# A change to a kernel

A Trainium2 kernel in raw Bass. Each change is traced through the code before it is run; then its result is given, and at the end why.

## The reference

~~~python
import jax, jax.numpy as jnp
from jax import lax
import numpy as np
D_MODEL = 1024
BATCH = 1
SEQ = 256
DEPTH = 2
N_MIXERS = 2
N_HEADS = 16
N_KV_HEADS = 4
HEAD_DIM = D_MODEL // N_HEADS
GROUP = N_HEADS // N_KV_HEADS
QKV_DIM = (N_HEADS + 2 * N_KV_HEADS) * HEAD_DIM
WINDOW = 128
BLOCK = 128
ROPE_THETA = 10000.0
CONV_WIDTH = 31
CONV_HALF = CONV_WIDTH // 2
D_FF = 3584
N_EXPERTS = 8
TOP_K = 2
LN_EPS = 1e-5
N_EVEN = (DEPTH + 1) // 2
N_ODD = DEPTH // 2
DN_ALPHA = (2 * DEPTH) ** 0.25
DN_BETA = (8 * DEPTH) ** -0.25
NEG_INF = -1e30
kernel_name = 'hybrid_swa_conformer_moe_deepnorm'
def layer_norm(x, g, b):
    xf = x.astype(jnp.float32)
    mu = jnp.mean(xf, axis=-1, keepdims=True)
    var = jnp.mean(jnp.square(xf - mu), axis=-1, keepdims=True)
    y = (xf - mu) * lax.rsqrt(var + LN_EPS) * g.astype(jnp.float32) + b.astype(jnp.float32)
    return y.astype(x.dtype)
def rope(t, cos, sin):
    tf = t.astype(jnp.float32)
    t1, t2 = jnp.split(tf, 2, axis=-1)
    rot = jnp.concatenate([-t2, t1], axis=-1)
    return (tf * cos[None, :, None, :] + rot * sin[None, :, None, :]).astype(t.dtype)
def windowed_gqa(x, w_qkv, sink, w_o):
    B, S, _ = x.shape
    nb = S // BLOCK
    qkv = x @ w_qkv
    q, k, v = jnp.split(qkv, [N_HEADS * HEAD_DIM, (N_HEADS + N_KV_HEADS) * HEAD_DIM], axis=-1)
    q = q.reshape(B, S, N_HEADS, HEAD_DIM)
    k = k.reshape(B, S, N_KV_HEADS, HEAD_DIM)
    v = v.reshape(B, S, N_KV_HEADS, HEAD_DIM)
    pos = jnp.arange(S, dtype=jnp.float32)
    inv_freq = ROPE_THETA ** (-jnp.arange(0, HEAD_DIM, 2, dtype=jnp.float32) / HEAD_DIM)
    ang = pos[:, None] * inv_freq[None, :]
    ang = jnp.concatenate([ang, ang], axis=-1)
    cos, sin = jnp.cos(ang), jnp.sin(ang)
    q = rope(q, cos, sin).reshape(B, nb, BLOCK, N_KV_HEADS, GROUP, HEAD_DIM)
    k = rope(k, cos, sin)
    def band(t):
        tp = jnp.pad(t, ((0, 0), (BLOCK, BLOCK), (0, 0), (0, 0)))
        tp = tp.reshape(B, nb + 2, BLOCK, N_KV_HEADS, HEAD_DIM)
        return jnp.concatenate([tp[:, :-2], tp[:, 1:-1], tp[:, 2:]], axis=2)
    kb, vb = band(k), band(v)
    s = jnp.einsum('bnqkgd,bnjkd->bnkgqj', q, kb).astype(jnp.float32) * (HEAD_DIM ** -0.5)
    blk = jnp.arange(nb)[:, None, None] * BLOCK
    qpos = blk + jnp.arange(BLOCK)[None, :, None]
    kpos = blk - BLOCK + jnp.arange(3 * BLOCK)[None, None, :]
    valid = (jnp.abs(kpos - qpos) <= WINDOW) & (kpos >= 0) & (kpos < S)
    s = jnp.where(valid[None, :, None, None], s, NEG_INF)
    sk = sink.astype(jnp.float32).reshape(N_KV_HEADS, GROUP)[None, None, :, :, None, None]
    m = jnp.maximum(jnp.max(s, axis=-1, keepdims=True), sk)
    p = jnp.exp(s - m)
    p = p / (jnp.sum(p, axis=-1, keepdims=True) + jnp.exp(sk - m))
    o = jnp.einsum('bnkgqj,bnjkd->bnqkgd', p.astype(vb.dtype), vb)
    return o.reshape(B, S, N_HEADS * HEAD_DIM) @ w_o
def conformer_conv(x, pw1_w, pw1_b, dw_w, dw_b, norm_g, norm_b, pw2_w, pw2_b):
    h = x @ pw1_w + pw1_b
    a, g = jnp.split(h, 2, axis=-1)
    h = a * jax.nn.sigmoid(g)
    h = lax.conv_general_dilated(
        h, dw_w[:, None, :].astype(h.dtype), window_strides=(1,),
        padding=[(CONV_HALF, CONV_HALF)],
        dimension_numbers=('NWC', 'WIO', 'NWC'),
        feature_group_count=D_MODEL) + dw_b
    h = jax.nn.silu(layer_norm(h, norm_g, norm_b))
    return h @ pw2_w + pw2_b
def swiglu(x, w_gate, w_up, w_down):
    return (jax.nn.silu(x @ w_gate) * (x @ w_up)) @ w_down
def moe_swiglu(x, router, w_gate, w_up, w_down):
    B, S, D = x.shape
    xt = x.reshape(B * S, D)
    logits = (xt @ router).astype(jnp.float32)
    top_v, top_i = lax.top_k(logits, TOP_K)
    gates = jax.nn.softmax(top_v, axis=-1)
    combine = jnp.sum(jax.nn.one_hot(top_i, N_EXPERTS, dtype=jnp.float32) * gates[..., None], axis=1)
    y = jnp.zeros((B * S, D), jnp.float32)
    for e in range(N_EXPERTS):
        y = y + combine[:, e:e + 1] * swiglu(xt, w_gate[e], w_up[e], w_down[e]).astype(jnp.float32)
    return y.astype(x.dtype).reshape(B, S, D)
def setup_inputs(seed: int = 0) -> dict:
    key = jax.random.key(seed)
    ks = jax.random.split(key, 24)
    f32 = jnp.float32
    def nrm(k, shape, scale):
        return jax.random.normal(k, shape, f32) * scale
    d_in = D_MODEL ** -0.5
    w_qk = nrm(ks[1], (N_EVEN, D_MODEL, (N_HEADS + N_KV_HEADS) * HEAD_DIM), d_in)
    w_v = nrm(ks[2], (N_EVEN, D_MODEL, N_KV_HEADS * HEAD_DIM), d_in * DN_BETA)
    return {
        'x': jax.random.normal(ks[0], (BATCH, SEQ, D_MODEL), f32),
        'attn_w_qkv': jnp.concatenate([w_qk, w_v], axis=-1),
        'attn_sink': nrm(ks[3], (N_EVEN, N_HEADS), 0.5),
        'attn_w_o': nrm(ks[4], (N_EVEN, N_HEADS * HEAD_DIM, D_MODEL), d_in * DN_BETA),
        'conv_pw1_w': nrm(ks[5], (N_ODD, D_MODEL, 2 * D_MODEL), d_in),
        'conv_pw1_b': nrm(ks[6], (N_ODD, 2 * D_MODEL), 0.02),
        'conv_dw_w': nrm(ks[7], (N_ODD, CONV_WIDTH, D_MODEL), CONV_WIDTH ** -0.5),
        'conv_dw_b': nrm(ks[8], (N_ODD, D_MODEL), 0.02),
        'conv_norm_g': 1.0 + nrm(ks[9], (N_ODD, D_MODEL), 0.02),
        'conv_norm_b': nrm(ks[10], (N_ODD, D_MODEL), 0.02),
        'conv_pw2_w': nrm(ks[11], (N_ODD, D_MODEL, D_MODEL), d_in * DN_BETA),
        'conv_pw2_b': nrm(ks[12], (N_ODD, D_MODEL), 0.02),
        'ffn_w_gate': nrm(ks[13], (N_EVEN, D_MODEL, D_FF), d_in),
        'ffn_w_up': nrm(ks[14], (N_EVEN, D_MODEL, D_FF), d_in),
        'ffn_w_down': nrm(ks[15], (N_EVEN, D_FF, D_MODEL), D_FF ** -0.5 * DN_BETA),
        'moe_router': nrm(ks[16], (N_ODD, D_MODEL, N_EXPERTS), d_in),
        'moe_w_gate': nrm(ks[17], (N_ODD, N_EXPERTS, D_MODEL, D_FF), d_in),
        'moe_w_up': nrm(ks[18], (N_ODD, N_EXPERTS, D_MODEL, D_FF), d_in),
        'moe_w_down': nrm(ks[19], (N_ODD, N_EXPERTS, D_FF, D_MODEL), D_FF ** -0.5 * DN_BETA),
        'ln_mix_g': 1.0 + nrm(ks[20], (DEPTH, D_MODEL), 0.02),
        'ln_mix_b': nrm(ks[21], (DEPTH, D_MODEL), 0.02),
        'ln_ffn_g': 1.0 + nrm(ks[22], (DEPTH, D_MODEL), 0.02),
        'ln_ffn_b': nrm(ks[23], (DEPTH, D_MODEL), 0.02),
    }
def reference(x, attn_w_qkv, attn_sink, attn_w_o, conv_pw1_w, conv_pw1_b, conv_dw_w, conv_dw_b,
              conv_norm_g, conv_norm_b, conv_pw2_w, conv_pw2_b, ffn_w_gate, ffn_w_up, ffn_w_down,
              moe_router, moe_w_gate, moe_w_up, moe_w_down, ln_mix_g, ln_mix_b, ln_ffn_g, ln_ffn_b):
    for i in range(DEPTH):
        j = i // N_MIXERS
        if i % N_MIXERS == 0:
            mix = windowed_gqa(x, attn_w_qkv[j], attn_sink[j], attn_w_o[j])
        else:
            mix = conformer_conv(x, conv_pw1_w[j], conv_pw1_b[j], conv_dw_w[j], conv_dw_b[j],
                                 conv_norm_g[j], conv_norm_b[j], conv_pw2_w[j], conv_pw2_b[j])
        x = layer_norm(DN_ALPHA * x + mix, ln_mix_g[i], ln_mix_b[i])
        if i % 2 == 0:
            ffn = swiglu(x, ffn_w_gate[j], ffn_w_up[j], ffn_w_down[j])
        else:
            ffn = moe_swiglu(x, moe_router[j], moe_w_gate[j], moe_w_up[j], moe_w_down[j])
        x = layer_norm(DN_ALPHA * x + ffn, ln_ffn_g[i], ln_ffn_b[i])
    return x
_drawn_inputs = setup_inputs
def setup_inputs(seed=0):
    import zlib
    import numpy as np
    out = dict(_drawn_inputs(seed))
    spreads = {}
    factors = {'attn_sink': 34.743,
     'conv_pw1_b': 8.0,
     'conv_dw_b': 6.663,
     'conv_norm_g': 8.0,
     'conv_norm_b': 22.55,
     'conv_pw2_b': 2.709}
    for name, (base, spread) in spreads.items():
        noise = np.random.default_rng([zlib.crc32(name.encode()), seed]).standard_normal(out[name].shape)
        drawn = base * np.exp(spread * noise) if base else spread * noise
        out[name] = __import__('jax').numpy.asarray(drawn.astype(out[name].dtype))
    for name, factor in factors.items():
        out[name] = (out[name] * factor).astype(out[name].dtype)
    return out
~~~

## The kernel

This version passes the check below. Parts that the changes do not touch are left out, as marked.

~~~python
from contextlib import ExitStack
import concourse.bass as bass
from concourse import mybir
import numpy as np
P = 128
D = 1024
T = 256
TT = T // P
KT = D // P
HEADS, KV, HD = 16, 4, 64
PAIRS = HEADS // 2
QT = PAIRS + KV // 2
TAPS, HALF_TAPS = 31, 15
FF = 3584
FB = FF // 512
EXPERTS = 8
BANK = 512
PANEL = 2048
RAW, SPLIT = 7, 3
# ... lines 20 to 26 stand in the diff
N_FFN = N_WO + 4
N_PW1 = N_FFN + PER_FFN
N_PW2 = N_PW1 + 8
N_MOE = N_PW2 + 4
# ... lines 31 to 36 left out
def build(nc, x, attn_w_qkv, attn_sink, attn_w_o, conv_pw1_w, conv_pw1_b, conv_dw_w, conv_dw_b,
# ... lines 38 to 44 left out
    def sb(name, shape, dt=fp32, where=ctx):
        return where.enter_context(nc.sbuf_tensor(name, shape, dt))
    def sem(name):
        return ctx.enter_context(nc.semaphore(name))
    with ctx:
# ... lines 50 to 63 left out
        psum = ctx.enter_context(nc.psum_tensor("psum", [P, 8, BANK], fp32))
# ... lines 65 to 87 left out
        hT_hi = sb("hT_hi", [P, TT, 4, P], f32r)
        hT_lo = sb("hT_lo", [P, TT, 4, P], f32r)
        conv = ExitStack()
        conv_rows = sb("conv_rows", [40, P], where=conv)
        tap_rows = sb("tap_rows", [32, D], where=conv)
        conv_cols = sb("conv_cols", [P, 40], where=conv)
        taps = sb("taps", [P, KT, 32], where=conv)
        sig = sb("sig", [P, 4, T], where=conv)
        glu = sb("glu", [P, KT, T + 2 * HALF_TAPS + 2], where=conv)
        cv = sb("cv", [P, KT, T], where=conv)
        cv_sq = sb("cv_sq", [P, KT, T], where=conv)
# ... lines 99 to 104 stand in the diff
        xg_hi = sb("xg_hi", [P, KT, T], f32r)
        xg_lo = sb("xg_lo", [P, KT, T], f32r)
        ye_hi = sb("ye_hi", [P, TT, D], f32r)
        ye_lo = sb("ye_lo", [P, TT, D], f32r)
        y_acc = sb("y_acc", [P, TT, D])
        router_x = y_acc[:, :, :].rearrange("p t d -> p (t d)").rearrange("p (k t) -> p k t", k=KT)
        pick = sb("pick", [P, TT, T], f32r)
        pickT = sb("pickT", [P, TT, T], f32r)
# ... lines 113 to 119 left out
        combine = sb("combine", [P, TT, EXPERTS + 1])
# ... lines 121 to 127 left out
        lo_ready = sem("lo_ready")
        panel_used = sem("panel_used")
# ... lines 130 to 140 left out
        tile_summed = sem("tile_summed")
# ... lines 142 to 148 left out
        pT_psum, pT_act, pT_dve = sem("pT_psum"), sem("pT_act"), sem("pT_dve")
        o_psum, o_hi, o_lo = sem("o_psum"), sem("o_hi"), sem("o_lo")
        silu_done, h_ready = sem("silu_done"), sem("h_ready")
        hT_psum, hT_hi_ready, hT_lo_ready = sem("hT_psum"), sem("hT_hi_ready"), sem("hT_lo_ready")
# ... lines 153 to 159 stand in the diff
        act_out, z_hi, z_lo = sem("act_out"), sem("z_hi"), sem("z_lo")
        x_scaled = sem("x_scaled")
        logits_psum, gate_arg_ready, gate_exp_ready = sem("logits_psum"), sem("gate_arg_ready"), sem("gate_exp_ready")
# ... lines 163 to 166 left out
        xg_psum, xg_hi_ready, xg_lo_ready = sem("xg_psum"), sem("xg_hi_ready"), sem("xg_lo_ready")
        ye_hi_ready, ye_lo_ready = sem("ye_hi_ready"), sem("ye_lo_ready")
        pickT_psum, pickT_ready = sem("pickT_psum"), sem("pickT_ready")
        scattered, y_added = sem("scattered"), sem("y_added")
# ... lines 171 to 190 left out
        def ffn_panels():
            for j in range(FB):
# ... lines 193 to 195 left out
                if j:
                    for half in range(2):
                        yield "down", j - 1, half
            for half in range(2):
                yield "down", FB - 1, half
        FFN_AT = {what: k for k, what in enumerate(ffn_panels())}
# ... lines 202 to 208 stand in the diff
            return ap.rearrange("p (h s d) -> p h s d", s=2, d=HD // 2)
        def rope_table(col, tt, n):
            t = consts[:, col + tt * 32:col + tt * 32 + 32]
            return t.unsqueeze(1).unsqueeze(1).broadcast_to([P, n, 2, 32]) if col == C_COS else \
                t.unsqueeze(1).broadcast_to([P, n, 32])
        block = ctx.enter_context(nc.Block())
        @block.sync
        def _(sp):
            def load(n0, e, dst_src):
                if n0 >= RAW:
                    sp.wait_ge(lo_ready, number(n0 - RAW + 1, e))
                for dst, src in dst_src:
                    sp.dma_start(dst, src).then_inc(landed[n0 % RAW], 16)
# ... lines 222 to 260 left out
        def _(pool):
# ... lines 262 to 269 left out
            for c in range(3):
                for tt in range(TT):
# ... lines 272 to 281 left out
                    nc.gpsimd.tensor_tensor(o, a, b, ALU.add).then_inc(rope_added, 1)
# ... lines 283 to 290 left out
            nc.gpsimd.memset(glu[:, :, :], 0.0).then_inc(pads_zero, 1)
            nc.gpsimd.memset(tap_rows[:, :], 0.0).then_inc(pads_zero, 1)
            nc.gpsimd.memset(mean_w[:, :], 1.0 / D).then_inc(pads_zero, 1)
            pool.wait_ge(pads_zero, 2)
            pool.dma_start(tap_rows[0:TAPS, :], conv_dw_w[0]).then_inc(conv_in, 16)
            for at, vec in ((0, conv_pw1_b), (16, conv_dw_b), (24, conv_norm_g), (32, conv_norm_b)):
                rows = vec.shape[1] // P
                pool.dma_start(conv_rows[at:at + rows, :], vec[0].rearrange("(r c) -> r c", c=P)).then_inc(conv_in, 16)
# ... lines 299 to 302 left out
            pool.wait_ge(xT_psum, 12)
            nc.gpsimd.tensor_scalar(X[:, :, :], X[:, :, :], ALPHA, None, ALU.mult).then_inc(x_scaled, 1)
            pool.wait_ge(x_scaled, 1)
# ... lines 306 to 311 stand in the diff
            load_norm(3, ln_ffn_g[1], ln_ffn_b[1])
            nc.gpsimd.memset(ye_hi[:, :, :].bitcast(fp32), 0.0).then_inc(ye_hi_ready, 1)
            nc.gpsimd.memset(ye_lo[:, :, :].bitcast(fp32), 0.0).then_inc(ye_lo_ready, 1)
            nc.gpsimd.memset(pickT[:, :, :].bitcast(fp32), 0.0).then_inc(pickT_ready, 1)
            nc.gpsimd.memset(slot[:, :, :], -1.0).then_inc(moe_zero, 1)
            nc.gpsimd.memset(combine[:, :, :], 0.0).then_inc(moe_zero, 1)
            pool.wait_ge(logits_psum, 1)
            nc.gpsimd.memset(y_acc[:, :, :], 0.0).then_inc(y_added, 1)
            root(3)
        @block.scalar
        def _(act):
            def round_panel(n0, e=None):
                act.wait_ge(landed[n0 % RAW], landed_at(n0, e))
                if n0 >= SPLIT:
                    act.wait_ge(panel_used, number(n0 - SPLIT + 1, e))
                nc.scalar.activation(w_hi[:, n0 % SPLIT, :], raw[:, n0 % RAW, :], ACT.Copy).then_inc(hi_ready, 1)
# ... lines 328 to 345 left out
            for s in range(PAIRS + 2):
# ... lines 347 to 362 left out
                if s >= 2:
                    j = s - 2
                    act.wait_ge(o_psum, j + 1)
                    nc.scalar.activation(xT_hi[:, j, :], bank(6 + j % 2, 0, T), ACT.Copy).then_inc(o_hi, 1)
# ... lines 367 to 369 left out
            def swiglu(first, e, nt, q0):
                def q(j):
                    return number_of(q0 + j, FB, e)
                def panel(kind, j, half):
                    if e is None and kind == "gate" and j == 0 and half == 0:
                        return
                    round_panel(first + FFN_AT[kind, j, half], e)
# ... lines 377 to 380 left out
                for j in range(FB):
# ... lines 382 to 388 left out
                    act.wait_ge(panel_used, number(first + FFN_AT["gate", j, 1] + 1, e))
                    if e is not None or j:
                        act.wait_ge(h_ready, q(j))
                    nc.scalar.activation(h_silu[:, 0:nt, :], psum[:, 0:nt, :], ACT.Silu).then_inc(silu_done, 1)
                    if e is not None and j == 1:
# ... lines 394 to 396 left out
                    if j:
                        panel("down", j - 1, 0)
                        panel("down", j - 1, 1)
# ... lines 400 to 409 stand in the diff
                    copy_gathered(e + 1, 3)
                    act.wait_ge(panel_used, number(first + PER_FFN, e))
                    nc.scalar.activation(ye_hi[:, 0:nt, :].rearrange("p s (k n) -> p (s k) n", k=2),
                                         psum[:, 4:4 + 2 * nt, :], ACT.Copy).then_inc(ye_hi_ready, 1)
            def copy_gathered(turn, i):
                act.wait_ge(xg_psum, turn * 4 + (i + 1))
                nc.scalar.activation(xg_hi[:, 2 * i:2 * i + 2, :].rearrange("p k t -> p (k t)"),
                                     bank(gather_bank(turn, i)),
                                     ACT.Copy).then_inc(xg_hi_ready, 1)
# ... lines 419 to 421 left out
            nc.scalar.activation(conv_cols[:, :], bank(0, 0, 40), ACT.Copy).then_inc(taps_ready, 1)
            nc.scalar.activation(taps[:, :, :].rearrange("p k t -> p (k t)"), bank(1, 0, KT * 32),
                                 ACT.Copy).then_inc(taps_ready, 1)
            round_panel(N_PW1 + 1)
            round_xT(2)
            act.wait_ge(taps_ready, 2)
            for n in range(N_PW1 + 2, N_PW1 + 8):
                round_panel(n)
                if n in (N_PW1 + 2, N_PW1 + 6):
                    c = (n - N_PW1) // 4
                    act.wait_ge(panel_used, n)
                    if c:
                        act.wait_ge(glu_done, 4)
                    for m in range(4):
                        col = 8 + 4 * c + m
                        nc.scalar.activation(sig[:, m, :], bank(4 + m, 0, T), ACT.Sigmoid,
                                             bias=conv_cols[:, col:col + 1]).then_inc(sig_done, 1)
            for t, m in enumerate(PE_TILES):
                def diagonal(i, tap, group):
# ... lines 441 to 443 left out
                    nc.scalar.activation(diag[:, i, :], ident, ACT.Copy, scale=tap).then_inc(diag_ready, 1)
# ... lines 445 to 449 left out
            for t, m in enumerate(PE_TILES):
                act.wait_ge(diag_used, 32 * (t + 1))
                nc.scalar.activation(cv[:, m, :], bank(t, 0, T), ACT.Identity,
                                     bias=conv_cols[:, 16 + m:17 + m]).then_inc(conv_act, 1)
# ... lines 454 to 489 left out
        def _(dve):
# ... lines 491 to 495 left out
            def rest_panel(n0, e=None):
                dve.wait_ge(hi_ready, number(n0 + 1, e))
                if n0 >= SPLIT:
                    dve.wait_ge(panel_used, number(n0 - SPLIT + 1, e))
                nc.vector.tensor_tensor(w_lo[:, n0 % SPLIT, :], raw[:, n0 % RAW, :],
                                        w_hi[:, n0 % SPLIT, :].bitcast(fp32), ALU.subtract).then_inc(lo_ready, 1)
# ... lines 502 to 534 left out
            for s in range(PAIRS + 3):
                if s < PAIRS:
# ... lines 537 to 548 left out
                    first = (2 * (s // 4)) * 4 + s % 4
# ... lines 550 to 581 left out
            def layer_norm(i, mix, alpha, wait_tile):
                halves = [slice(512 * k, 512 * k + 512) for k in range(2)]
                dve.wait_ge(gb_in, 32 * (i + 1))
                for tt in range(TT):
                    wait_tile(tt)
                    for k, s in enumerate(halves):
                        nc.vector.scalar_tensor_tensor(X[:, tt, s], X[:, tt, s], alpha, mix(tt, k),
                                                       ALU.mult, ALU.add).then_inc(dve_done, 1)
# ... lines 590 to 596 left out
                    nc.vector.tensor_scalar(var_eps[:, tt:tt + 1], mean_var[:, tt, 1:2], LN_EPS, None,
                                            ALU.add).then_inc(var_ready, 1)
                    for k, s in enumerate(halves):
                        nc.vector.scalar_tensor_tensor(X[:, tt, s], X[:, tt, s], mean_var[:, tt, 0:1],
                                                       ln_gb[:, 0, s], ALU.subtract, ALU.mult).then_inc(dve_done, 1)
                        steps[0] += 1
                    dve.wait_ge(rstd_ready, 2 * i + tt + 1)
                    for k, s in enumerate(halves):
                        dve.wait_ge(dve_done, steps[0] - 1 + k)
                        nc.vector.scalar_tensor_tensor(X[:, tt, s], X[:, tt, s], rstd[:, tt:tt + 1],
                                                       ln_gb[:, 1, s], ALU.mult, ALU.add).then_inc(x_ready, 1)
            def summed(i, panels):
                return lambda tt: dve.wait_ge(panel_used, panels) if tt else dve.wait_ge(tile_summed, i + 1)
            layer_norm(0, lambda tt, k: bank(2 * tt + k), ALPHA, summed(0, N_WO + 4))
            rest_xT(1)
            def swiglu(first, e, nt, q0):
                def q(j):
                    return number_of(q0 + j, FB, e)
                def panel(kind, j, half):
                    if e is None and kind == "gate" and j == 0 and half == 0:
                        return
                    rest_panel(first + FFN_AT[kind, j, half], e)
                def rest_hT(j):
                    dve.wait_ge(hT_hi_ready, q(j) + 1)
                    flat = lambda t: t[:, 0:nt].rearrange("p t k n -> p t (k n)")
                    nc.vector.tensor_tensor(flat(hT_lo), psum[:, 2:2 + nt, :], flat(hT_hi).bitcast(fp32),
                                            ALU.subtract).then_inc(hT_lo_ready, 1)
                for j in range(FB):
                    if j or e is None:
                        panel("gate", j, 0)
                        panel("gate", j, 1)
# ... lines 628 to 635 stand in the diff
                        one_hot(bass.ds(e + 1, 1))
                    if j:
                        panel("down", j - 1, 0)
                        panel("down", j - 1, 1)
                    dve.wait_ge(panel_used, number(first + FFN_AT["up", j, 1] + 1, e))
                    dve.wait_ge(silu_done, q(j) + 1)
                    if e is not None or j:
                        dve.wait_ge(hT_psum, q(j))
                    nc.vector.tensor_tensor(h[:, 0:nt, :], h_silu[:, 0:nt, :], psum[:, 2:2 + nt, :],
                                            ALU.mult).then_inc(h_ready, 1)
# ... lines 646 to 655 stand in the diff
                    copy_gathered(e + 1, 3)
                    dve.wait_ge(ye_hi_ready, e + 2)
                    rows = lambda t: t[:, 0:nt, :].rearrange("p s (k n) -> p (s k) n", k=2)
                    nc.vector.tensor_tensor(rows(ye_lo), psum[:, 4:4 + 2 * nt, :], rows(ye_hi).bitcast(fp32),
                                            ALU.subtract).then_inc(ye_lo_ready, 1)
            def copy_gathered(turn, i):
                dve.wait_ge(xg_psum, turn * 4 + (i + 1))
                nc.vector.tensor_copy(xg_lo[:, 2 * i:2 * i + 2, :].rearrange("p k t -> p (k t)"),
                                      bank(gather_bank(turn, i) + 1)).then_inc(xg_lo_ready, 1)
            def one_hot(e):
                for tt in range(TT):
# ... lines 667 to 686 stand in the diff
                dve.wait_ge(panel_used, N_PW1 + 4 * c + 4)
                for m in range(4):
                    col = 4 * c + m
                    dve.wait_ge(sig_done, col + 1)
                    nc.vector.scalar_tensor_tensor(glu[:, col, HALF_TAPS:HALF_TAPS + T], bank(m, 0, T),
                                                   conv_cols[:, col:col + 1], sig[:, m, :], ALU.add,
                                                   ALU.mult).then_inc(glu_done, 1)
            def convolve(tiles, done, first_tap, taps_end):
                if first_tap == 0:
                    for m in tiles:
                        nc.vector.tensor_scalar(cv[:, m, :], glu[:, m, 0:T], taps[:, m, 0:1],
                                                conv_cols[:, 16 + m:17 + m], ALU.mult, ALU.add).then_inc(conv_dve, 1)
                with dve.Fori(max(first_tap, 1), taps_end) as tap:
                    for i, m in enumerate(tiles):
                        dve.wait_ge(conv_dve, tap * len(tiles) + (done + i + 1 - len(tiles)))
                        nc.vector.scalar_tensor_tensor(cv[:, m, :], glu[:, m, bass.ds(tap, T)],
                                                       taps[:, m, bass.ds(tap, 1)], cv[:, m, :], ALU.mult,
                                                       ALU.add).then_inc(conv_dve, 1)
            for n in range(N_PW1 + 2, N_PW1 + 5):
                rest_panel(n)
# ... lines 707 to 721 stand in the diff
            for m in halves:
                nc.vector.tensor_tensor(cv[:, m, :], cv[:, m, :], by_token(4), ALU.subtract).then_inc(centred, 1)
            rest_panel(N_PW2)
            dve.wait_ge(cvar_psum, 1)
            nc.vector.tensor_scalar(cv_var[:, :], bank(5, 0, TT), LN_EPS, None, ALU.add).then_inc(cvar_ready, 1)
            dve.wait_ge(crstd_ready, 1)
            for tt in range(TT):
                nc.vector.tensor_scalar(diag[:, tt, :], ident, cv_rstd[:, tt:tt + 1], None,
                                        ALU.mult).then_inc(crstd_diag, 1)
            dve.wait_ge(crstd_psum, 1)
            for m in halves:
                nc.vector.tensor_tensor(cv[:, m, :], cv[:, m, :], by_token(6), ALU.mult).then_inc(scaled, 1)
            rest_panel(N_PW2 + 1)
            for i, m in enumerate(halves):
                dve.wait_ge(z_hi, i + 1)
                nc.vector.tensor_tensor(xT_lo[:, m, :], cv_sq[:, m, :], xT_hi[:, m, :].bitcast(fp32),
                                        ALU.subtract).then_inc(z_lo, 1)
# ... lines 739 to 766 left out
            nc.vector.memset(combine[:, :, 0:1], 0.0).then_inc(chosen_ready, 1)
# ... lines 768 to 785 left out
            rest_panel(N_MOE + 1)
# ... lines 787 to 789 left out
            with dve.Fori(0, EXPERTS) as e:
                both_tiles = dve.value_load(two_tiles[0:1, bass.ds(e, 1)], min_val=0, max_val=1)
                with dve.If(both_tiles > 0):
# ... lines 793 to 799 stand in the diff
        def _(pe):
            def three_passes(o, st, mv, start, stop):
                nc.tensor.matmul(o, st[0], mv[0], start=start, stop=False)
                nc.tensor.matmul(o, st[0], mv[1], start=False, stop=False)
                return nc.tensor.matmul(o, st[1], mv[0], start=False, stop=stop)
            def both(hi, lo, *at):
                return hi[at], lo[at]
            def panel(n0, a, b):
                return w_hi[:, n0 % SPLIT, a:b], w_lo[:, n0 % SPLIT, a:b]
            def wide_panel(n0, e, half, banks, lhs):
                pe.wait_ge(lo_ready, number(n0 + 1, e))
                for tt, b in enumerate(banks):
                    for kk in range(4):
# ... lines 813 to 829 stand in the diff
            def transpose_x(r):
                def put(kt, tt):
                    at = (kt % 2) * T + tt * P
                    return nc.tensor.transpose(bank(XT_BANK[r] + kt // 2, at, at + P), X[:, tt, kt * P:kt * P + P],
# ... lines 834 to 858 left out
            for b in range(QT // 2):
                for j in (2 * b, 2 * b + 1):
                    for tt in range(TT):
                        at = (j % 2) * T + tt * P
# ... lines 863 to 866 left out
            for s in range(PAIRS + 3):
# ... lines 868 to 877 left out
                if 2 <= s < PAIRS + 2:
# ... lines 879 to 883 left out
                    for b in range(2):
                        for kt in range(TT):
                            for qb in range(TT):
                                at = kt * T + qb * P
# ... lines 888 to 890 left out
                if s >= 3:
# ... lines 892 to 896 left out
                    for kt in range(TT):
                        for b in range(2):
                            kv = 2 * (j // 4) + b
                            last = nc.tensor.matmul(psum[HD * b:HD * b + HD, 6 + j % 2, 0:T],
                                                    v[:, kt, kv * HD:kv * HD + HD], pT[:, j % 2, b, kt, :],
                                                    start=kt == 0, stop=kt == 1)
# ... lines 903 to 921 stand in the diff
                    if e is not None or j:
                        pe.wait_ge(silu_done, q(j))
# ... lines 924 to 932 stand in the diff
                                                           pick[:, tt, st * P:st * P + P].bitcast(fp32), ident)
                        last.then_inc(pickT_psum, 1)
                    if e is not None or j:
                        pe.wait_ge(hT_lo_ready, q(j))
                    for half in range(2):
# ... lines 938 to 943 stand in the diff
                            pe.wait_ge(silu_done, q(j) + 1)
                            gather(e + 1, 0)
                        down(j - 1, 1)
                    if e is not None and j == 0:
# ... lines 948 to 950 left out
                    pe.wait_ge(h_ready, q(j) + 1)
                    for tt in range(nt):
                        for kk in range(4):
# ... lines 954 to 967 stand in the diff
                elif i:
                    pe.wait_ge(xg_hi_ready, turn * 4 + i)
                    pe.wait_ge(xg_lo_ready, turn * 4 + i)
                else:
                    pe.wait_ge(pick_ready, turn + 1)
                for b, part in enumerate((xT_hi, xT_lo)):
                    rows = part[:, :, :].rearrange("p k t -> p (k t)")
                    for kk in range(2):
                        for tt in range(TT):
                            at = tt * D + (2 * i + kk) * P
                            last = nc.tensor.matmul(bank(gather_bank(turn, i) + b, kk * T, kk * T + T),
                                                    rows[:, at:at + P], pick[:, tt, :],
                                                    start=tt == 0, stop=tt == 1)
                last.then_inc(xg_psum, 1)
            def scatter():
                for tt in range(TT):
# ... lines 984 to 989 left out
                    last.then_inc(scattered, 1)
# ... lines 991 to 998 left out
            pe.wait_ge(taps_ready, 2)
            transpose_x(2)
            for i in range(4):
                banks = range(4, 8) if i % 2 == 0 else range(0, 4)
                if i == 2:
                    pe.wait_ge(sig_done, 4)
                if i == 3:
                    pe.wait_ge(glu_done, 4)
                for half in range(2):
                    wait_xT(2, half)
                    n0 = N_PW1 + 2 * i + half
                    pe.wait_ge(lo_ready, n0 + 1)
                    for m, b in enumerate(banks):
                        for kk in range(4):
                            at = 512 * kk + P * m
# ... lines 1014 to 1017 left out
                    last.then_inc(panel_used, 1)
            pe.wait_ge(sig_done, 8)
            pe.wait_ge(glu_done, 8)
            for t, m in enumerate(PE_TILES):
                for i in range(TAP_GROUP):
                    pe.wait_ge(diag_ready, 32 * t + i + 1)
                    nc.tensor.matmul(bank(t, 0, T), diag[:, i, :], glu[:, m, i:i + T], start=i == 0,
                                     stop=False, skip_group_check=True).then_inc(diag_used, 1)
                with pe.Fori(1, 32 // TAP_GROUP) as group:
                    for i in range(TAP_GROUP):
                        pe.wait_ge(diag_ready, group * TAP_GROUP + (32 * t + i + 1))
                        last = nc.tensor.matmul(bank(t, 0, T), diag[:, i, :],
# ... lines 1030 to 1053 stand in the diff
            pe.wait_ge(rx_act, 2)
            pe.wait_ge(rx_dve, 2)
            for tt in range(TT):
                for kt in range(KT):
                    last = nc.tensor.matmul(bank(tt, 0, EXPERTS), router_x[:, kt, tt * P:tt * P + P], router[:, kt, :],
                                            start=kt == 0, stop=kt == KT - 1)
# ... lines 1060 to 1065 left out
            nc.tensor.matmul(bank(4, 0, EXPERTS), ones, chosen[:, 1, :], start=False, stop=True).then_inc(slot_psum, 1)
            pe.wait_ge(routed, 1)
            def g_cols(kt, tt):
                at = (slice(None), kt, slice(tt * P, tt * P + P))
                return xg_hi[at], xg_lo[at]
            pe.wait_ge(x_hi_ready, 1)
            pe.wait_ge(x_lo_ready, 1)
            for i in range(4):
# ... lines 1074 to 1081 stand in the diff
                    swiglu(N_MOE, e, 1, FB, g_cols)
            pe.wait_ge(ye_lo_ready, EXPERTS + 1)
            pe.wait_ge(pickT_ready, EXPERTS + 1)
            scatter()
# ... lines 1086 to 1100 left out
    for tt in range(TT):
# ... lines 1102 to 1122 left out
~~~

## The check

Each version is built for the chip and then run in the instruction-level simulator with its race detector on. The run must end, and the outputs must be finite and agree with the reference within bounds. A version can fail by a data race, a semaphore race, a deadlock, NaN or inf, wrong values, a read of memory that it has not written, or a refusal by the build. The simulator fills memory that was never written with NaN and refuses most reads of bytes that still belong to an earlier tile. The race detector takes semaphore waits and drains, with what follows from them, as order. Queue order serves between TensorE's matmuls and transposes, except in the row-tile case below; on another engine it does not order a compute instruction's write after an earlier compute instruction's read, whatever the distance. It also counts as data races, when nothing orders them, two engines on one PSUM bank and 32-partition quadrant, reads included; two matmuls from different row tiles of one tiling mode into one bank and quadrant; and two Pool instructions in which different Q7 cores both read or both write the same 16 partitions, the cores being counted from each operand's start partition. A wait on an engine's compute instruction covers its earlier compute instructions. Most reads of SBUF or PSUM bytes last written under another tensor's name are refused, padding included.

## Change 1, to the kernel above

~~~diff
--- before.py
+++ after.py
@@ -20,7 +20,7 @@
 PER_FFN = 6 * FB
 LN_EPS = 1e-5
 ALPHA = 4.0 ** 0.25
-DVE_TILES, PE_TILES = (0, 1, 2, 3, 4), (5, 6, 7)
+DVE_EARLY, DVE_LATE, POOL_TILE, PE_TILES = (0, 1, 2), (4,), 3, (5, 6, 7)
 TAP_GROUP = 4
 N_QKV = 0
 N_WO = N_QKV + 6
@@ -99,6 +99,7 @@
         cv_var = sb("cv_var", [P, TT], where=conv)
         cv_rstd = sb("cv_rstd", [P, TT], where=conv)
         diag = sb("diag", [P, TAP_GROUP, P], where=conv)
+        pool_term = sb("pool_term", [P, T], where=conv)
         pw2_b = sb("pw2_b", [P, D], where=conv)
         mean_w = sb("mean_w", [P, P], where=conv)
         conv.close()
@@ -153,7 +154,8 @@
         pads_zero, conv_colsT, taps_ready = sem("pads_zero"), sem("conv_colsT"), sem("taps_ready")
         sig_done, glu_done = sem("sig_done"), sem("glu_done")
         diag_ready, diag_used = sem("diag_ready"), sem("diag_used")
-        conv_act, conv_dve = sem("conv_act"), sem("conv_dve")
+        conv_act, conv_dve, conv_pool = sem("conv_act"), sem("conv_dve"), sem("conv_pool")
+        pool_term_ready = sem("pool_term_ready")
         mean_psum, centred, squared, cvar_psum = sem("mean_psum"), sem("centred"), sem("squared"), sem("cvar_psum")
         cvar_ready, crstd_ready, scaled = sem("cvar_ready"), sem("crstd_ready"), sem("scaled")
         crstd_diag, crstd_psum = sem("crstd_diag"), sem("crstd_psum")
@@ -202,7 +204,7 @@
         G_B, U_B, Y_B = (0, 1), (2, 3), ((4, 5), (6, 7))
         XT_BANK = (4, 4, 0, 4)
         def gather_bank(turn, i):
-            return 2 * i if isinstance(turn, int) else 0
+            return 2 * i if isinstance(turn, int) else (0, 0, 2, 2)[i]
         def bank(i, a=0, b=BANK):
             return psum[:, i, a:b]
         def heads_view(ap):
@@ -306,6 +308,17 @@
             pool.wait_ge(conv_in, 96)
             for tt in range(TT):
                 nc.gpsimd.tensor_tensor(X[:, tt, :], X[:, tt, :], pw2_b[:, :], ALU.add).then_inc(x_scaled, 1)
+            m = POOL_TILE
+            pool.wait_ge(taps_ready, 2)
+            pool.wait_ge(glu_done, 4)
+            nc.gpsimd.tensor_scalar(cv[:, m, :], glu[:, m, 0:T], taps[:, m, 0:1], conv_cols[:, 16 + m:17 + m],
+                                    ALU.mult, ALU.add).then_inc(conv_pool, 1)
+            with pool.Fori(1, TAPS) as tap:
+                pool.wait_ge(conv_pool, tap)
+                nc.gpsimd.tensor_scalar(pool_term[:, :], glu[:, m, bass.ds(tap, T)], taps[:, m, bass.ds(tap, 1)],
+                                        None, ALU.mult).then_inc(pool_term_ready, 1)
+                pool.wait_ge(pool_term_ready, tap)
+                nc.gpsimd.tensor_tensor(cv[:, m, :], cv[:, m, :], pool_term[:, :], ALU.add).then_inc(conv_pool, 1)
             pool.wait_ge(cvar_ready, 1)
             nc.gpsimd.tensor_tensor(cv_rstd[:, :], cv_var[:, :], minus_half[:, :], ALU.pow).then_inc(crstd_ready, 1)
             root(2)
@@ -400,10 +413,11 @@
                 if e is not None:
                     copy_gathered(e + 1, 0)
                 panel("down", FB - 1, 0)
-                panel("down", FB - 1, 1)
                 round_hT(FB - 1)
                 if e is not None:
                     copy_gathered(e + 1, 1)
+                panel("down", FB - 1, 1)
+                if e is not None:
                     round_panel(first + PER_FFN, e)
                     copy_gathered(e + 1, 2)
                     round_panel(first + PER_FFN + 1, e)
@@ -628,8 +642,10 @@
                     if j:
                         rest_hT(j - 1)
                     if e is not None and j == 1:
-                        add_scattered(e)
+                        add_scattered(e, 0)
                     panel("up", j, 0)
+                    if e is not None and j == 1:
+                        add_scattered(e, 1)
                     panel("up", j, 1)
                     if e is not None and j == 2:
                         dve.wait_ge(pickT_psum, e + 1)
@@ -646,10 +662,11 @@
                 if e is not None:
                     copy_gathered(e + 1, 0)
                 panel("down", FB - 1, 0)
-                panel("down", FB - 1, 1)
                 rest_hT(FB - 1)
                 if e is not None:
                     copy_gathered(e + 1, 1)
+                panel("down", FB - 1, 1)
+                if e is not None:
                     rest_panel(first + PER_FFN, e)
                     copy_gathered(e + 1, 2)
                     rest_panel(first + PER_FFN + 1, e)
@@ -667,20 +684,19 @@
                     last = nc.vector.tensor_scalar(pick[:, tt, :], consts[:, C_IOTA:C_IOTA + T], slot[:, tt, e], None,
                                                    ALU.is_equal)
                 last.then_inc(pick_ready, 1)
-            def add_scattered(e):
-                for tt in range(TT):
-                    dve.wait_ge(scattered, e * 2 + (tt + 1))
-                    for k in range(2):
-                        s = slice(512 * k, 512 * k + 512)
-                        gate = combine[:, tt, e:e + 1] if e is EXPERTS else combine[:, tt, bass.ds(e, 1)]
-                        dve.wait_ge(y_added, e * 4 + 1)
-                        nc.vector.scalar_tensor_tensor(y_acc[:, tt, s], bank(4 + 2 * tt + k), gate, y_acc[:, tt, s],
-                                                       ALU.mult, ALU.add).then_inc(y_added, 1)
+            def add_scattered(e, tt):
+                dve.wait_ge(scattered, e * 2 + (tt + 1))
+                for k in range(2):
+                    s = slice(512 * k, 512 * k + 512)
+                    gate = combine[:, tt, e:e + 1] if e is EXPERTS else combine[:, tt, bass.ds(e, 1)]
+                    dve.wait_ge(y_added, e * 4 + 1)
+                    nc.vector.scalar_tensor_tensor(y_acc[:, tt, s], bank(4 + 2 * tt + k), gate, y_acc[:, tt, s],
+                                                   ALU.mult, ALU.add).then_inc(y_added, 1)
             swiglu(N_FFN, None, TT, 0)
             rest_panel(N_PW1)
-            rest_panel(N_PW1 + 1)
             layer_norm(1, lambda tt, k: bank(4 + 2 * tt + k), ALPHA, summed(1, N_FFN + PER_FFN))
             rest_xT(2)
+            rest_panel(N_PW1 + 1)
             dve.wait_ge(taps_ready, 2)
             dve.wait_ge(pads_zero, 3)
             def gated(c):
@@ -707,15 +723,14 @@
             gated(0)
             rest_panel(N_PW1 + 5)
             rest_panel(N_PW1 + 6)
-            early = DVE_TILES[:4]
             dve.wait_ge(glu_done, 4)
-            convolve(early, 0, 0, 4)
+            convolve(DVE_EARLY, 0, 0, 4)
             rest_panel(N_PW1 + 7)
-            convolve(early, 0, 4, 10)
+            convolve(DVE_EARLY, 0, 4, 10)
             gated(1)
-            convolve(early, 0, 10, TAPS)
+            convolve(DVE_EARLY, 0, 10, TAPS)
             dve.wait_ge(glu_done, 8)
-            convolve(DVE_TILES[4:], 4 * TAPS, 0, TAPS)
+            convolve(DVE_LATE, TAPS * len(DVE_EARLY), 0, TAPS)
             by_token = lambda b: bank(b, 0, T).unsqueeze(1).broadcast_to([P, KT // 2, T])
             halves = [slice(4 * i, 4 * i + 4) for i in range(2)]
             dve.wait_ge(mean_psum, 1)
@@ -793,7 +808,8 @@
                     swiglu(N_MOE, e, TT, FB)
                 with dve.Else():
                     swiglu(N_MOE, e, 1, FB)
-            add_scattered(EXPERTS)
+            for tt in range(TT):
+                add_scattered(EXPERTS, tt)
             layer_norm(3, lambda tt, k: y_acc[:, tt, 512 * k:512 * k + 512], ALPHA,
                        lambda tt: dve.wait_ge(y_added, 4 * EXPERTS + 2 * tt + 3))
         @block.tensor
@@ -813,17 +829,28 @@
                         last = three_passes(bank(b), lhs(4 * half + kk, tt), panel(n0, 512 * kk, 512 * kk + 512),
                                             half == 0 and kk == 0, half == 1 and kk == 3)
                 return last.then_inc(panel_used, 1)
-            def tall_panel(n0, e, banks, lhs, start, stop):
+            def tall_tile(n0, tt, pair, lhs, start, stop):
+                for kk in range(2):
+                    for k, b in enumerate(pair):
+                        at = D * kk + 512 * k
+                        last = three_passes(bank(b), lhs(kk, tt), panel(n0, at, at + 512),
+                                            start and kk == 0, stop and kk == 1)
+                return last
+            def tall_panel(n0, e, banks, lhs, start, stop=False):
                 pe.wait_ge(lo_ready, number(n0 + 1, e))
                 for tt, pair in enumerate(banks):
-                    for kk in range(2):
-                        for k, b in enumerate(pair):
-                            at = D * kk + 512 * k
-                            last = three_passes(bank(b), lhs(kk, tt), panel(n0, at, at + 512),
-                                                start and kk == 0, stop and kk == 1)
-                    if e is None and stop and tt == 0:
-                        last.then_inc(tile_summed, 1)
+                    last = tall_tile(n0, tt, pair, lhs, start, stop)
                 return last.then_inc(panel_used, 1)
+            def last_tall_panels(n0, banks, lhs0, lhs1):
+                for tt, pair in enumerate(banks):
+                    if tt == 0:
+                        pe.wait_ge(lo_ready, n0 + 1)
+                    first = tall_tile(n0, tt, pair, lhs0, False, False)
+                    if tt == 0:
+                        pe.wait_ge(lo_ready, n0 + 2)
+                        tall_tile(n0 + 1, tt, pair, lhs1, False, True).then_inc(tile_summed, 1)
+                first.then_inc(panel_used, 1)
+                tall_tile(n0 + 1, tt, pair, lhs1, False, True).then_inc(panel_used, 1)
             def x_cols(kt, tt):
                 at = (slice(None), kt, slice(tt * P, tt * P + P))
                 return xT_hi[at], xT_lo[at]
@@ -903,19 +930,21 @@
                     last.then_inc(o_psum, 1)
             pe.wait_ge(o_lo, PAIRS)
             pe.wait_ge(masked, 2 * PAIRS)
-            for i in range(4):
-                tall_panel(N_WO + i, None, ((0, 1), (2, 3)), lambda kk, tt: x_cols(2 * i + kk, tt), i == 0, i == 3)
+            x_tiles = [lambda kk, tt, i=i: x_cols(2 * i + kk, tt) for i in range(4)]
+            for i in range(2):
+                tall_panel(N_WO + i, None, ((0, 1), (2, 3)), x_tiles[i], i == 0)
+            last_tall_panels(N_WO + 2, ((0, 1), (2, 3)), x_tiles[2], x_tiles[3])
             transpose_x(1)
             def swiglu(first, e, nt, q0, lhs):
                 gb, ub, yb = G_B[:nt], U_B[:nt], Y_B[:nt]
                 def q(j):
                     return number_of(q0 + j, FB, e)
+                def hidden(half):
+                    return lambda kk, tt: (hT_hi[:, tt, 2 * half + kk, :], hT_lo[:, tt, 2 * half + kk, :])
                 def down(j, half):
                     if half == 0:
                         pe.wait_ge(hT_lo_ready, q(j) + 1)
-                    def hidden(kk, tt):
-                        return hT_hi[:, tt, 2 * half + kk, :], hT_lo[:, tt, 2 * half + kk, :]
-                    tall_panel(first + FFN_AT["down", j, half], e, yb, hidden, j == 0 and half == 0,
+                    tall_panel(first + FFN_AT["down", j, half], e, yb, hidden(half), j == 0 and half == 0,
                                j == FB - 1 and half == 1)
                 for j in range(FB):
                     last_block = e is not None and j == FB - 1
@@ -924,9 +953,12 @@
                     for half in range(2):
                         if e is None and j == 0:
                             wait_xT(1, half)
+                        elif e is not None and j == 0:
+                            pe.wait_ge(xg_hi_ready, e * 4 + (2 + 2 * half))
+                            pe.wait_ge(xg_lo_ready, e * 4 + (2 + 2 * half))
                         wide_panel(first + FFN_AT["gate", j, half], e, half, gb, lhs)
                     if e is not None and j == 1:
-                        pe.wait_ge(y_added, e * 4 + 5)
+                        pe.wait_ge(y_added, e * 4 + 3)
                         for st in range(TT):
                             for tt in range(TT):
                                 last = nc.tensor.transpose(bank(4, st * T + tt * P, st * T + tt * P + P),
@@ -938,6 +970,7 @@
                         wide_panel(first + FFN_AT["up", j, half], e, half, ub, lhs)
                     if e is not None and j == 1:
                         pe.wait_ge(pickT_ready, e + 2)
+                        pe.wait_ge(y_added, e * 4 + 5)
                     if j:
                         down(j - 1, 0)
                         if last_block:
@@ -954,14 +987,15 @@
                             last = nc.tensor.transpose(bank(ub[tt], kk * P, kk * P + P), h[:, tt, kk * P:kk * P + P],
                                                        ident)
                     last.then_inc(hT_psum, 1)
-                if e is not None:
-                    gather(e + 1, 1)
+                if e is None:
+                    pe.wait_ge(hT_lo_ready, FB)
+                    last_tall_panels(first + PER_FFN - 2, yb, hidden(0), hidden(1))
+                    return
+                gather(e + 1, 1)
                 down(FB - 1, 0)
-                if e is not None:
-                    gather(e + 1, 2)
+                gather(e + 1, 2)
                 down(FB - 1, 1)
-                if e is not None:
-                    gather(e + 1, 3)
+                gather(e + 1, 3)
             def gather(turn, i):
                 if isinstance(turn, int):
                     pe.wait_ge(pick_ready, 1)
@@ -1030,24 +1064,32 @@
                                                 glu[:, m, bass.ds(group * TAP_GROUP + i, T)], start=False,
                                                 stop=False, skip_group_check=True)
                         last.then_inc(diag_used, 1)
-            pe.wait_ge(conv_dve, TAPS * len(DVE_TILES))
-            pe.wait_ge(conv_act, len(PE_TILES))
-            for m in range(KT):
-                last = nc.tensor.matmul(bank(4, 0, T), mean_w[:, :], cv[:, m, :], start=m == 0, stop=m == KT - 1)
+            tiles = DVE_EARLY + (POOL_TILE,) + PE_TILES + DVE_LATE
+            for k, m in enumerate(tiles):
+                if m in PE_TILES:
+                    pe.wait_ge(conv_act, PE_TILES.index(m) + 1)
+                elif m == POOL_TILE:
+                    pe.wait_ge(conv_pool, TAPS)
+                else:
+                    pe.wait_ge(conv_dve, TAPS * (len(DVE_EARLY) if m in DVE_EARLY else len(DVE_EARLY + DVE_LATE)))
+                last = nc.tensor.matmul(bank(4, 0, T), mean_w[:, :], cv[:, m, :], start=k == 0, stop=k == KT - 1)
             last.then_inc(mean_psum, 1)
-            pe.wait_ge(squared, 2)
-            for tt in range(TT):
-                for m in range(KT):
-                    last = nc.tensor.matmul(bank(5, tt, tt + 1), cv_sq[:, m, tt * P:tt * P + P], mean_w[:, 0:1],
-                                            start=m == 0, stop=m == KT - 1)
+            for i in range(2):
+                pe.wait_ge(squared, i + 1)
+                for tt in range(TT):
+                    for m in range(4 * i, 4 * i + 4):
+                        last = nc.tensor.matmul(bank(5, tt, tt + 1), cv_sq[:, m, tt * P:tt * P + P], mean_w[:, 0:1],
+                                                start=m == 0, stop=m == KT - 1, skip_group_check=True)
             last.then_inc(cvar_psum, 1)
             pe.wait_ge(crstd_diag, 2)
             for tt in range(TT):
                 last = nc.tensor.matmul(bank(6, tt * P, tt * P + P), ones, diag[:, tt, :], start=True, stop=True)
             last.then_inc(crstd_psum, 1)
-            for i in range(4):
-                pe.wait_ge(z_lo, 1 + i // 2)
-                tall_panel(N_PW2 + i, None, ((0, 1), (2, 3)), lambda kk, tt: x_cols(2 * i + kk, tt), i == 0, i == 3)
+            pe.wait_ge(z_lo, 1)
+            for i in range(2):
+                tall_panel(N_PW2 + i, None, ((0, 1), (2, 3)), x_tiles[i], i == 0)
+            pe.wait_ge(z_lo, 2)
+            last_tall_panels(N_PW2 + 2, ((0, 1), (2, 3)), x_tiles[2], x_tiles[3])
             pe.wait_ge(scaled, 2)
             transpose_x(3)
             pe.wait_ge(router_in, 16)
@@ -1074,8 +1116,6 @@
                 gather(0, i)
             with pe.Fori(0, EXPERTS) as e:
                 both_tiles = pe.value_load(two_tiles[0:1, bass.ds(e, 1)], min_val=0, max_val=1)
-                pe.wait_ge(xg_hi_ready, e * 4 + 4)
-                pe.wait_ge(xg_lo_ready, e * 4 + 4)
                 with pe.If(both_tiles > 0):
                     swiglu(N_MOE, e, TT, FB, g_cols)
                 with pe.Else():
~~~

### Trace

**Step 1. The hunks in order.**
- Constants: the conv tiles become `DVE_EARLY` (0,1,2), `DVE_LATE` (4), `POOL_TILE` 3 and `PE_TILES` (5,6,7).
- New `pool_term` (1 KiB a partition), with semaphores `conv_pool` and `pool_term_ready`.
- `gather_bank` with a register turn: 0,0,2,2.
- Pool convolves tile 3.
- ACT and DVE: the panel for `down FB-1, 1` moves after `round_hT`/`rest_hT` and `copy_gathered` 1.
- `add_scattered` is split by tile around `up j,0`.
- `rest_panel(N_PW1 + 1)` moves after `rest_xT(2)`.
- `convolve` gets the new tile lists.
- PE: `tall_tile`, `last_tall_panels`, `x_tiles`, `hidden`; the xg waits move into the gate panels; the pickT wait becomes `+3`, with `+5` later.
- PE: mean matmuls are reordered with waits per tile (bank 4). Variance matmuls are split by half (bank 5).

**Step 2. Pool convolution.** Is the chain closed? The first `tensor_scalar` raises `conv_pool` to 1. Trip tap=1 waits 1, writes `pool_term`, waits `pool_term_ready` 1, adds, and makes `conv_pool` 2. Tap=15 waits 15 and 15. Tap=30 waits 30 and ends at 31 = `TAPS`, which PE awaits. Each rewrite of `pool_term` follows `conv_pool` ≥ tap, so the earlier read is complete. `glu` tile 3 is covered by `glu_done` 4 and the scalars by `taps_ready` 2. All operands are SBUF tensors starting at partition 0, so each core keeps its own 16 partitions.

**Step 3. Overlay.** Do the shifted `pw2_b` and `mean_w` meet later writers too early? `mean_w` now reaches roughly byte 43,184 of the conv region, so it overlaps `pick` and the start of `pickT`. Pool's `pickT` memset comes after `pool.wait_ge(cvar_ready, 1)`, which follows `cvar_psum`, hence every PE read of `mean_w`. The last `pool_term` read precedes `conv_pool` 31, then `mean_psum`, then `cvar_ready`. The later MoE tensors extend past the conv tensors, so no new space is needed.

**Step 4. DVE convolution counts.** Early: tap 0 gives 3 increments. At tap=1, i=0 the wait is 3+(0+0+1-3)=1; the last early count is 93. Late: `done`=93, tap 0 makes 94; tap=1 waits 1+93=94; the end is 124. PE waits 31·3=93 for tiles 0 to 2 and 31·4=124 for tile 4. These agree.

**Step 5. `last_tall_panels`.** Can PE wait for a panel that needs its own release? PE needs `lo_ready` n0+2 before releasing n0. Splitting panel n0+1 needs `panel_used` ≥ (n0+1)-3+1 = n0-1, meaning panels through n0-2, which are already done. Tile 0 accumulates n0 and n0+1, then raises `tile_summed`; tile 1 follows, with two `panel_used` increments in order. All use `start=False` onto banks opened by earlier panels, and tile pairs occupy different banks. `tile_summed` still rises once per dense product. The moved `rest_panel(N_PW1 + 1)` keeps its place in `lo_ready` order, and `layer_norm(1, ...)` depends on panels before `N_PW1`. No cycle.

**Step 6. MoE gathers.** Gather 0 goes to banks 0,1 after `silu_done` q(6)+1. Gather 1 reuses 0,1 after `xg_hi_ready` and `xg_lo_ready` reach turn*4+1. Gather 2 uses 2,3, which `rest_hT` reads; `down(FB - 1, 0)` waits `hT_lo_ready` first. Gather 3 waits on 3 copies. The next expert's gate half 0 waits e*4+2 (chunks 0 to 3, banks 0,1 copied out) and half 1 waits e*4+4. For e=0, turn 0 supplies 4; for e=7, it needs 32 from eight turns. ACT's next-gate panel needs `down 5,1`, and its successor needs `down 6,0`; PE issues both after copies that already precede those panels on ACT and DVE. No cycle.

**Step 7. Scatter.** `y_added` starts at 1. After `add_scattered(e, 0)` it is e*4+3, freeing banks 4,5; the pickT transposes use bank 4 only. `down` waits e*4+5 before writing 4 to 7. DVE's `up 1,0` panel is index 6 and needs panels through 3, already used; the second add then runs. For e=0 the values are 3 and 5, for e=7 they are 31 and 33. The tail calls keep both tiles. The lines copying pickT are left out.

**Step 8. Mean matmuls.** Is bank 4 opened once? Tile 0 has k=0 and tile 4 has k=7, one group. PE waited `sig_done` 8 earlier, so sigmoid reads of bank 4 are over. ACT may still read banks 5 to 7's conv outputs at banks 0 to 2, which differ from bank 4.

**Step 9. Variance matmuls.** `start=m == 0` now runs inside `for i`, then `tt`. The outputs are `bank(5, 0, 1)` and `bank(5, 1, 2)`, the same bank and all four quadrants.
- i=0, tt=0: m=0 clears bank 5's bits and writes column 0; m=1..3 add. Column 0 holds S0..S3.
- i=0, tt=1: m=0 has `start=True`. The Trainium skill's PSUM page says a first matmul clears the written bits of the whole 2 KiB bank over the quadrants written, keeping the data. Column 0's bit is cleared; column 1 then collects four terms.
- i=1, tt=0: m=4 has `start=False` and meets a clear bit in column 0, so it overwrites S0..S3. m=5..7 add. Column 0 ends as S4..S7 alone.
- i=1, tt=1: column 1's bit is still set, so it gets all eight.

The old order finished column 0 before opening column 1, so its clear was harmless. Does anything flag the new order? `skip_group_check=True` disables the group check, and the same page says the chip raises no error. All accesses are PE writes in queue order, so no race either.

**Step 10. Consequence.** `cv_var[:, 0]` holds the variance from channels 512 to 1023 divided by 1024, about half the true value. `pow` with minus one half gives a scale about 1.4 times too large for tokens 0 to 127. It stays positive and finite. `cv` is scaled by it, passed through silu, the second pointwise product, the norm and routing, so half the rows of the output are off far beyond rounding.

**Step 11. Weighing.** Ordering and waits closed in steps 2 to 8. The lost half-sum is certain on every schedule, and the run should end with finite numbers. The forecast is wrong values, from tile 0's variance.

Verdict before the run: it gives wrong values (chance of passing: 4 in 100).

### Result

The version gave wrong values.

~~~text
output 0 (1, 256, 1024): relative error 9.457e-02 (under 2e-2 is asked for); farthest at (0, 21, 999): 1.4399302005767822 for 0.6649158000946045
~~~

## Trying a fix

Step 9 found the fault: `start=m == 0` at `tt` 1 clears column 0's written bits between its halves. Token 21, the farthest error at 1.4399 against 0.6649, lies in tile 0. One clear for bank 5 is needed, and only the first matmul there should make it.

~~~diff
--- before.py
+++ after.py
@@ -1080,5 +1080,5 @@
                     for m in range(4 * i, 4 * i + 4):
                         last = nc.tensor.matmul(bank(5, tt, tt + 1), cv_sq[:, m, tt * P:tt * P + P], mean_w[:, 0:1],
-                                                start=m == 0, stop=m == KT - 1, skip_group_check=True)
+                                                start=m == 0 and tt == 0, stop=m == KT - 1, skip_group_check=True)
             last.then_inc(cvar_psum, 1)
             pe.wait_ge(crstd_diag, 2)
~~~

The matmul at `tt` 0, `m` 0 clears the whole bank before either column is written. Column 1's first matmul then meets a clear bit and overwrites; every later one adds, so both columns collect eight terms. The split by `squared` stays, and no wait, count or byte of space changes. The remaining risk is a smaller numerical fault hidden under this error; the completed run makes ordering faults unlikely. Chance of passing: 95 in 100.

The patched version passed the check.

The pass confirms that bank 5 needs its clear only once; the patched version was not run on a chip. The patch cures the fault and gives up nothing: both halves still start on their own `squared` count, and no wait is added. The printed code shows no other place to mend. The other hunks were run only together, so none is proven alone.

## Why change 1 failed

The rule is on the Trainium skill's PSUM page: two accumulation groups open at once in one bank and quadrant cannot both use `first_mm`, because the second clears the first group's bits. A chip is harmed too: that page measured the lost partial sum on trn2, with no error raised.

The trace in hindsight. The forecast was right, and steps 9 and 10 decided it.

One wording is false: step 8 has "banks 5 to 7's conv outputs at banks 0 to 2". These are tiles 5 to 7, copied from `bank(t, 0, T)`, that is banks 0 to 2. Its conclusion stands. Step 6 is loose where it has PE issue both panels after copies: `gather(e + 1, 0)`, which comes just before `down 5,1`, waits for no copy of its turn, and only `down 6,0` comes after one, through `gather(e + 1, 1)`. That leaves PE with fewer waits, so the finding of no cycle stands.

The recounted numbers hold: 93 and 124 for `conv_dve`, panel index 6, and `y_added` 31 and 33. The index is read from the order in which PE takes the panels, since the lines of `ffn_panels` that yield the gate and up panels are left out.

The patched version passed with every other hunk unchanged, which supports the conclusions of steps 2 to 8 in the simulator. Step 7 leaves the pickT copy to left-out lines.

To carry over. When a loop over accumulation steps is moved outside the loop over outputs, check whether two groups with `start=True` are now open at once in one PSUM bank and quadrant, above all where `skip_group_check=True` is added.
